# A change to a kernel

A Trainium2 kernel in Tile. Each change is traced through the code before it is run; then its result is given, and at the end why.

## The inputs

From the reference program:

~~~python
D_MODEL = 1024
BATCH = 1
SEQ = 256
DEPTH = 2
CHUNK = 64
Q_BLOCK = 128
EPS = 1e-6
ROPE_THETA = 10000.0
A_HEADS = D_MODEL // 128
A_DK = 64
A_DV = 64
B_HEADS = D_MODEL // 128
B_DH = 64
C_DH = 64
C_DV = 2 * C_DH
C_HEADS = D_MODEL // C_DV
N_GROUPS = 4
EXPERTS_PER_GROUP = 8
TOP_K_IN_GROUP = 2
D_EXPERT = D_MODEL // 2
N_EVEN = (DEPTH + 1) // 2
N_ODD = DEPTH // 2
_EVEN_COLS = (A_HEADS * A_DK, A_HEADS * A_DK, A_HEADS * A_DV, A_HEADS * A_DV,
              B_HEADS * B_DH, B_HEADS * B_DH, B_HEADS * B_DH, B_HEADS)
EVEN_IN = sum(_EVEN_COLS)
EVEN_SPLITS = tuple(int(c) for c in np.cumsum(_EVEN_COLS)[:-1])
EVEN_OUT = A_HEADS * A_DV + B_HEADS * B_DH
ODD_IN = C_HEADS * (2 * C_DH + 2 * C_DH + C_DV)
ODD_OUT = C_HEADS * C_DV
kernel_name = 'hybrid_hgrn2_fox_diffattn_hmoe'
~~~

The reference program's inputs, by name, type and shape:

~~~text
x: float32 [1, 256, 1024]
positions: int32 [1, 256]
hgrn_lb_logits: float32 [2, 512]
norm_mix: float32 [2, 1024]
norm_ffn: float32 [2, 1024]
even_w_in: float32 [1, 1024, 3592]
even_w_out: float32 [1, 1024, 1024]
fox_f_bias: float32 [1, 8]
hgrn_out_norm: float32 [1, 64]
fox_q_norm: float32 [1, 64]
fox_k_norm: float32 [1, 64]
odd_w_in: float32 [1, 1024, 3072]
odd_w_out: float32 [1, 1024, 1024]
diff_q_norm: float32 [1, 64]
diff_k_norm: float32 [1, 64]
diff_lambda_q1: float32 [1, 64]
diff_lambda_k1: float32 [1, 64]
diff_lambda_q2: float32 [1, 64]
diff_lambda_k2: float32 [1, 64]
diff_subln: float32 [1, 128]
moe_router_group: float32 [2, 1024, 4]
moe_router_expert: float32 [2, 4, 1024, 8]
moe_w_gate: float32 [2, 4, 8, 1024, 512]
moe_w_up: float32 [2, 4, 8, 1024, 512]
moe_w_down: float32 [2, 4, 8, 512, 1024]
~~~

## The kernel

This version passes the check below. Parts that the changes do not touch are left out, as marked.

~~~python
import math
from contextlib import ExitStack
import concourse.bass as bass
import concourse.tile as tile
from concourse import mybir
from concourse._compat import with_exitstack
F32 = mybir.dt.float32
F32R = mybir.dt.float32r
I32 = mybir.dt.int32
U32 = mybir.dt.uint32
AF = mybir.ActivationFunctionType
ALU = mybir.AluOpType
AX = mybir.AxisListType
PSUM = bass.MemoryType.PSUM
P = 128
D = 1024
S = 256
NT = S // P
KD = D // P
FE = 512
NE = 32
CAP = 32
NEXTRA = 2 * S // CAP
EPS = 1e-6
NEG = -1e30
LAMBDA_INIT = 0.8 - 0.6 * math.exp(-0.3)
SLOTS = 22
SPLIT = (5, 6)
# ... lines 29 to 31 left out
C_TRI, C_CM, C_LVL, C_SEL, C_IOTA, C_INV = 134, 262, 390, 582, 646, 902
C_E, C_G, C_PAD, C_SUM, C_N = 934, 966, 998, 1038, 1070
V_GM, V_GR, V_GF, V_LB, V_HG, V_SUB, V_LAM, V_FB = 0, 16, 32, 48, 56, 57, 58, 62
V_FQ, V_FK, V_DQ, V_DK, V_N = 70, 71, 72, 136, 200
def _pi2():
    out, rest = [6.28125], 2.0 * math.pi - 6.28125
    for q in (2.0 ** -17, 2.0 ** -27):
        out.append(math.floor(rest / q) * q)
        rest -= out[-1]
    return out + [rest]
PI2 = _pi2()
class Slots:
    def __init__(self, nc, pool, chunks, n, reserve):
        self.nc, self.pool, self.chunks, self.n = nc, pool, chunks, n
        self.live, self.reserve = 0, reserve
        self.issued, self.taken = [], 0
    def tile(self, dt=F32):
        return self.pool.tile([P, 2048], dt, name="w", tag="w", bufs=self.n)
    def alloc(self, dt=F32):
        assert self.reserve > 0
        self.reserve -= 1
        self.live += 1
        return self.tile(dt)
    def hold(self):
        t = self.alloc()
        self.nc.gpsimd.memset(t[:, 0:1], 0.0)
        return t
    def halves(self):
        t = self.hold()
        return t[:, 0:1024], t[:, 1024:2048]
    def free(self, n=1, keep=0):
        self.live -= n
        self.reserve += keep
        self.pump()
    def pump(self, most=1000):
        while most > 0 and self.live + self.reserve < self.n and len(self.issued) < len(self.chunks):
            src, k = self.chunks[len(self.issued)]
            w = self.tile().rearrange("p (k f) -> p k f", k=k)
            self.nc.sync.dma_start(out=w, in_=src)
            self.issued.append(w)
            self.live += 1
            most -= 1
    def take(self):
        self.taken += 1
        return self.issued[self.taken - 1]
class Banks:
    def __init__(self, a, b):
        self.t = (a, b)
    def __getitem__(self, i):
        return self.t[i[1]][i[0], i[2]]
@with_exitstack
def hybrid_kernel(ctx: ExitStack, tc: tile.TileContext, x, pos, vec, wr, wbf, const,
                  w_in0, w_out0, w_in1, w_out1, w_gate, w_up, w_down, out):
    nc = tc.nc
    V, A, G, T = nc.vector, nc.scalar, nc.gpsimd, nc.tensor
    cst = ctx.enter_context(tc.tile_pool(name="cst", bufs=1))
    ring = ctx.enter_context(tc.tile_pool(name="ring", bufs=SLOTS))
    sc = ctx.enter_context(tc.tile_pool(name="sc", bufs=2))
    ps = ctx.enter_context(tc.tile_pool(name="ps", bufs=2, space=PSUM))
    n_small = [0]
    def s2(shape):
        return sc.tile(shape, F32, name="s2", tag="s2", bufs=5)
    def sm(shape, dt=F32):
        n_small[0] += 1
        few = math.prod(shape[1:]) <= 8
        return sc.tile(shape, dt, name=f"sm{n_small[0]}", tag="few" if few else "sm", bufs=16 if few else 7)
    def pa(shape):
        return ps.tile(shape, F32, name="pa", tag="pa", bufs=4)
    def pb(shape):
        return ps.tile(shape, F32, name="pb", tag="pb", bufs=2)
    def pc():
        return Banks(*[ps.tile([P, 512], F32, name="pc", tag="pc", bufs=2) for _ in range(2)])
    h = cst.tile([P, NT, D], F32, name="h")
    ct = cst.tile([P, C_N], F32, name="ct")
    vt = cst.tile([P, V_N], F32, name="vt")
    posi = cst.tile([P, NT], I32, name="posi")
    wrt = cst.tile([P, KD, 40], F32, name="wrt")
    own = cst.tile([P, 512], F32, name="own")
# ... lines 110 to 112 left out
    RA = cst.tile([P, NT, NE], F32, name="RA")
    CW = cst.tile([P, NT, NE], F32, name="CW")
    tab = cst.tile([1, 2 * NEXTRA + 1], I32, name="tab")
    wbh = cst.tile([P, 2, KD, 8], F32R, name="wbh")
    rsm = cst.tile([P, NT], F32, name="rsm")
# ... lines 118 to 130 left out
    def cols(w, j):
        v = w.rearrange("(k p) f -> p k f", p=P)
        return [(v[:, 4 * a:4 * a + 4, 512 * j:512 * j + 512], 4) for a in range(2)]
    def cols_T(w, j):
        v = w.rearrange("(k p) f -> p k f", p=P)
        return [(v[:, :, 512 * j + 256 * a:512 * j + 256 * a + 256], 8) for a in range(2)]
    def rows(w, j):
        v = w.rearrange("(k p) c -> p k c", p=P)
        return [(v[:, 2 * j:2 * j + 2, :], 2)]
# ... lines 140 to 142 left out
    def experts(l):
        r = []
        for e in range(NE):
            i = l * NE + e
            r += [(v[i][:, 4 * a:4 * a + 4, :], 4) for v in (gate_v, up_v) for a in range(2)]
            r += [(down_v[i][:, :, 512 * a:512 * a + 512], 4) for a in range(2)]
        return r
# ... lines 150 to 161 left out
    R = Slots(nc, ring, chunks, SLOTS, RES0)
# ... lines 163 to 166 left out
    nc.sync.dma_start(out=posi, in_=pos)
    def router(l):
        nc.sync.dma_start(out=wrt, in_=wr[:, l])
        G.tensor_tensor(out=wrt, in0=wrt, in1=vt[:, V_GR + 8 * l:V_GR + 8 * l + 8].unsqueeze(2).broadcast_to([P, KD, 40]),
                        op=ALU.mult)
    router(0)
    R.pump()
    def rstd_of(dst, ssq, n):
        A.activation(out=dst, in_=ssq, func=AF.Ln, scale=1.0 / n, bias=eps)
        return A.activation(out=dst, in_=dst, func=AF.Exp, scale=-0.5)
# ... lines 177 to 190 left out
    def norm_factors():
        for t in range(NT):
            ss = sm([P, 2])
            for n in range(2):
                c = slice(512 * n, 512 * n + 512)
                junk = s2([P, 512])
                A.activation(out=junk, in_=h[:, t, c], func=AF.Square, accum_out=ss[:, n:n + 1])
            rs = rsm[:, t:t + 1]
            V.tensor_tensor(out=rs, in0=ss[:, 0:1], in1=ss[:, 1:2], op=ALU.add)
            rstd_of(rs, rs, D)
    def mm3(out, lhsT, rhs, start, stop):
        T.matmul(out=out, lhsT=lhsT[0], rhs=rhs[0], start=start, stop=False)
        T.matmul(out=out, lhsT=lhsT[0], rhs=rhs[1], start=False, stop=False)
        return T.matmul(out=out, lhsT=lhsT[1], rhs=rhs[0], start=False, stop=stop)
    class Weights:
        def __init__(self, n, slots):
            self.n, self.free = n, slots
            self.ready, self.rest = [], []
            self.ahead()
        def ahead(self):
            while self.n > 0 and self.free > 0:
                self.n -= 1
                self.free -= 1
# ... lines 214 to 227 left out
        def next(self):
            self.ahead()
            return self.ready.pop(0)
        def done(self):
            self.free += 1
            R.free(1, keep=1 if self.n > 0 else 0)
    def proj_tok(uT, W):
        pts = [pa([P, 512]) for _ in range(NT)]
        def part(t, k, w):
            W.last = mm3(pts[t], uT(k, t * P, (t + 1) * P), [x[:, k % 2, :] for x in w], k == 0, k == KD - 1)
# ... lines 238 to 244 left out
        for t in range(NT):
            for k in range(4, 8):
                part(t, k, w[k // 2 - 2])
                if t == 1 and k % 2 == 1:
                    W.done()
        return pts
    def proj_T(uT, W):
        pt = pa([P, 2, S])
        for m in range(2):
            hi, lo = W.next()
            for k in range(KD):
                mm3(pt[:, m, :], (hi[:, k, :], lo[:, k, :]), uT(k), k == 0, k == KD - 1)
            W.done()
        return pt
    def keep_busy(n):
        pt = pb([P, 512])
        for _ in range(n):
            last = T.matmul(out=pt, lhsT=ident, rhs=ct[:, 0:512], start=True, stop=True)
        return last
    def head_norm(pt, t):
        pv = pt.rearrange("p (n d) -> p n d", d=64)
        sq = s2([P, 8, 64])
        A.activation(out=sq, in_=pv, func=AF.Square, scale=rsm[:, t:t + 1])
        ss = sm([P, 8])
        V.tensor_reduce(out=ss, in_=sq, axis=AX.X, op=ALU.add)
        rs = sm([P, 8])
        rstd_of(rs, ss, 64)
        V.tensor_scalar(out=rs, in0=rs, scalar1=rsm[:, t:t + 1], scalar2=None, op0=ALU.mult)
        qn = s2([P, 8, 64])
        V.tensor_tensor(out=qn, in0=pv, in1=rs.unsqueeze(2).broadcast_to([P, 8, 64]), op=ALU.mult)
        return qn
    def transpose_heads(qn, dst, t, gain=None):
        pt = pb([P, 4, P])
        q2 = qn.rearrange("p n d -> p (n d)")
        for m in range(4):
            T.transpose(out=pt[:, m, :], in_=q2[:, m * P:(m + 1) * P], identity=ident)
        if gain is None:
            A.copy(out=dst[:, :, t * P:(t + 1) * P], in_=pt)
        else:
            A.mul(out=dst[:, :, t * P:(t + 1) * P], in_=pt, mul=gain)
    def scores(qT, kT, m, L, bias0, bias1):
        pt = pc()
        for q, k, o in ((slice(0, P), slice(0, P), slice(0, P)), (slice(P, S), slice(0, S), slice(P, P + S))):
            for hp in range(2):
                r = slice(64 * hp, 64 * hp + 64)
                T.matmul(out=pt[:, hp, o], lhsT=qT[r, m, q], rhs=kT[r, m, k], start=True, stop=True, tile_position=(64 * hp, 0))
        mx = sm([P, 4])
        for hp in range(2):
# ... lines 293 to 298 left out
        V.tensor_scalar(out=nm, in0=mx, scalar1=-1.0, scalar2=None, op0=ALU.mult)
# ... lines 300 to 307 left out
        V.reciprocal(out=rc, in_=sums)
        return rc
    def p_transposed(probs, PT):
        pt = pc()
        for i, pr in enumerate(probs):
            for b in range(3):
                T.transpose(out=pt[:, i, b * P:(b + 1) * P], in_=pr[:, b * P:(b + 1) * P], identity=ident)
        A.copy(out=PT[:, 0, :], in_=pt[:, 0, 0:384])
        V.tensor_copy(out=PT[:, 1, :], in_=pt[:, 1, 0:384])
    def apply_probs(ot, v0, v1, p0, p1):
        n = range(len(ot))
        for i in n:
            T.matmul(out=ot[i][:, 0:P], lhsT=v0[i], rhs=p0[i][:, 0:P], start=True, stop=True)
        for i in n:
            T.matmul(out=ot[i][:, P:S], lhsT=v0[i], rhs=p0[i][:, P:S], start=True, stop=False)
        for i in n:
            T.matmul(out=ot[i][:, P:S], lhsT=v1[i], rhs=p1[i], start=False, stop=True)
    def maps():
        x = [R.hold() for _ in range(3)]
        PT = [w[:, 768 * i:768 * i + 768].rearrange("p (n c) -> p n c", n=2) for w in x[0:2] for i in range(2)]
        Ls = [[x[2][:, 384 * (2 * i + j):384 * (2 * i + j) + 384] for j in range(2)] for i in range(2)]
        Ls.append([w[:, 1536:1920] for w in x[0:2]])
        return PT, Ls
    class OutProj:
        def __init__(self, W):
            self.acc = [pc(), Banks(pa([P, 512]), pa([P, 512]))]
            self.W = W
        def mm(self, t, n, k, start, stop):
            o, w = self.o
            return mm3(self.acc[t][:, n, :], [a[:, k, t * P:(t + 1) * P] for a in o],
                       [a[:, 0, 512 * n:512 * n + 512] for a in w], start, stop)
        def block(self, o, k, start):
            self.o = o, self.W.next()
            for t in range(NT):
                for n in range(2):
                    self.mm(t, n, k, start, False)
            self.W.done()
        def first(self, o):
            for k in range(4):
                self.block(o, k, k == 0)
            R.free(1)
        def second(self, o):
            for k in range(2):
                self.block(o, k, False)
            self.w = [(o, self.W.next()) for _ in range(2)]
        def finish(self, t, n):
            for k in range(2):
                self.o = self.w[k]
                m = self.mm(t, n, 2 + k, False, k == 1)
            c = slice(512 * n, 512 * n + 512)
            V.tensor_tensor(out=h[:, t, c], in0=h[:, t, c], in1=self.acc[t][:, n, :], op=ALU.add)
            return m
        def done(self):
            for _ in range(2):
                self.W.done()
            R.free(1)
    def even():
        v4 = lambda a: a.rearrange("p (m t) -> p m t", m=4)
        uT, ia, iv = transposed(vt[:, V_GM:V_GM + 8])
        W = Weights(36, SPLIT[0])
        with tc.issue_after(ia.ins):
            norm_factors()
        pr = pb([P, S])
        for t in range(NT):
            T.matmul(out=pr[:, t * P:(t + 1) * P], lhsT=rsm[:, t:t + 1].broadcast_to([P, P]), rhs=ident, start=True,
                     stop=True)
        A.copy(out=RB, in_=pr)
# ... lines 375 to 378 left out
        e2 = sm([P, 2, 4])
        with tc.issue_after(ia.ins), tc.issue_after(iv.ins):
            lbl = vt[:, V_LB:V_LB + 8].rearrange("p (r m) -> p r m", r=2)
            V.tensor_tensor(out=m_, in0=lbl[:, 0, :], in1=lbl[:, 1, :], op=ALU.max)
# ... lines 383 to 415 left out
        for m2 in range(2):
# ... lines 417 to 420 left out
            V.tensor_tensor(out=Aq[:, c, :], in0=q[:, c, :], in1=f[:, c, :], op=ALU.mult)
        with tc.issue_after(last.ins):
            A.preload_act_table_set(SET6)
        pf = pb([8, S])
# ... lines 425 to 429 left out
        V.tensor_tensor(out=z, in0=pf, in1=RB[0:8], op=ALU.mult)
        V.tensor_scalar(out=z, in0=z, scalar1=vt[0:8, V_FB:V_FB + 1], scalar2=None, op0=ALU.add)
        V.scalar_tensor_tensor(out=az, in0=z, scalar=-1.0, in1=z, op0=ALU.mult, op1=ALU.min)
        A.activation(out=az, in_=az, func=AF.Exp)
        A.activation(out=az, in_=az, func=AF.Ln, bias=one[0:8])
        V.scalar_tensor_tensor(out=z, in0=z, scalar=0.0, in1=az, op0=ALU.min, op1=ALU.subtract)
        V.tensor_tensor_scan(out=ncum, data0=one[0:8].broadcast_to([8, S]), data1=z, initial=0.0, op0=ALU.mult,
                             op1=ALU.subtract)
        Tcur = [f_]
        Toff = [0]
        def diag_level(i, rhs):
            pt = pc()
            for m in range(4):
                for t in range(NT):
                    for b in range(4):
                        c = slice(t * P + 32 * b, t * P + 32 * b + 32)
                        for hp in range(2):
                            r = slice(64 * hp, 64 * hp + 64)
                            T.matmul(out=pt[32 * b:32 * b + 32, hp, (2 * m + t) * 32:(2 * m + t) * 32 + 32],
                                     lhsT=B[r, m, c], rhs=rhs[r, m, c], start=True, stop=True,
                                     tile_position=(64 * hp, 32 * b))
            mask = ct[:, C_LVL + 32 * i:C_LVL + 32 * i + 32].bitcast(I32)
            for hp in range(2):
                V.copy_predicated(out=D32[:, hp, :, :], mask=mask.unsqueeze(1).broadcast_to([P, 8, 32]),
                                  data=pt[:, hp, 0:256].rearrange("p (x t) -> p x t", t=32))
        def double(hh):
            x_ = 1024 // (2 * hh)
            av = Aq_.rearrange("p (x two r) -> p x two r", two=2, r=hh)
            bv = B_.rearrange("p (x two r) -> p x two r", two=2, r=hh)
            tv = Tcur[0].rearrange("p (x two) -> p x two", two=2)
            V.tensor_tensor(out=av[:, :, 1, :], in0=av[:, :, 1, :], in1=tv[:, :, 0:1].broadcast_to([P, x_, hh]),
                            op=ALU.mult)
            V.tensor_tensor(out=bv[:, :, 0, :], in0=bv[:, :, 0, :], in1=tv[:, :, 1:2].broadcast_to([P, x_, hh]),
                            op=ALU.mult)
            nt = Ts[:, Toff[0]:Toff[0] + x_]
            Toff[0] += x_
            V.tensor_tensor(out=nt, in0=tv[:, :, 0], in1=tv[:, :, 1], op=ALU.mult)
            Tcur[0] = nt
        def level32():
            pt = pc()
            for m in range(4):
                for t in range(NT):
                    for c2 in range(2):
                        c = t * P + 64 * c2
                        for hp in range(2):
                            r = slice(64 * hp, 64 * hp + 64)
                            T.matmul(out=pt[64 * c2:64 * c2 + 32, hp, (2 * m + t) * 32:(2 * m + t) * 32 + 32],
                                     lhsT=B[r, m, c:c + 32], rhs=Aq[r, m, c + 32:c + 64], start=True, stop=True,
                                     tile_position=(64 * hp, 64 * c2))
            for hp in range(2):
                for c2 in range(2):
# ... lines 481 to 484 left out
        def level64():
            pt = pc()
            for m in range(4):
                for t in range(NT):
                    c = t * P
                    for hp in range(2):
                        r = slice(64 * hp, 64 * hp + 64)
                        T.matmul(out=pt[0:64, hp, (2 * m + t) * 64:(2 * m + t) * 64 + 64],
                                 lhsT=B[r, m, c:c + 64], rhs=Aq[r, m, c + 64:c + P], start=True, stop=True,
                                 tile_position=(64 * hp, 0))
            for hp in range(2):
                src = pt[0:64, hp, :].rearrange("p (m t x) -> p m t x", m=4, t=2)
                A.copy(out=STh[hp][0:64, :, 64:P], in_=src[:, :, 0, :])
                A.copy(out=ST1[0:64, hp, :, 64:P], in_=src[:, :, 1, :])
        def level128():
            pt = pc()
            for m in range(4):
                for hp in range(2):
                    r = slice(64 * hp, 64 * hp + 64)
                    T.matmul(out=pt[:, hp, m * P:(m + 1) * P], lhsT=B[r, m, 0:P], rhs=Aq[r, m, P:S],
                             start=True, stop=True)
            for hp in range(2):
                A.copy(out=STh[hp][:, :, P:S], in_=pt[:, hp, :].rearrange("p (m x) -> p m x", m=4))
# ... lines 508 to 518 left out
        V.tensor_scalar(out=gq, in0=vt[:, V_FQ:V_FQ + 1], scalar1=0.125, scalar2=None, op0=ALU.mult)
# ... lines 520 to 528 left out
        def softmax(m):
            L = Ls[m % 3]
# ... lines 531 to 550 left out
        for t, pt in enumerate(proj_tok(uT, W)):
            A.mul(out=va[:, t, :], in_=pt, mul=rsm[:, t:t + 1])
        oA, oB = (tuple(v4(a[:, 1024 * i:1024 * i + 1024]) for i in range(2)) for a in [R.alloc(F32R), R.alloc(F32R)])
        def pv(m, v, s0, s1):
            ot = pb([P, S])
            c = [slice((2 * m + hp) * 64, (2 * m + hp) * 64 + 64) for hp in range(2)]
            apply_probs([ot[64 * hp:64 * hp + 64] for hp in range(2)], [v[:, 0, i] for i in c], [v[:, 1, i] for i in c],
                        [s0(hp) for hp in range(2)], [s1(hp) for hp in range(2)])
            return ot
# ... lines 560 to 570 left out
        for t, pt in enumerate(proj_tok(uT, W)):
            A.mul(out=vb[:, t, :], in_=pt, mul=rsm[:, t:t + 1])
        R.free(2)
        for m in range(4):
# ... lines 575 to 589 left out
        op = OutProj(W)
        op.first(oB)
        R.free(1)
        op.second(oA)
        return op
    def rope_tables():
        posf = sm([P, NT])
        V.tensor_copy(out=posf, in_=posi)
        ang = sm([P, NT, 32])
        V.tensor_tensor(out=ang, in0=ct[:, C_INV:C_INV + 32].unsqueeze(1).broadcast_to([P, NT, 32]),
                        in1=posf.unsqueeze(2).broadcast_to([P, NT, 32]), op=ALU.mult)
        turns = sm([P, NT, 32])
        V.tensor_scalar(out=turns, in0=ang, scalar1=1.0 / (2.0 * math.pi), scalar2=None, op0=ALU.mult)
        V.tensor_scalar(out=turns, in0=turns, scalar1=12582912.0, scalar2=None, op0=ALU.add)
        V.tensor_scalar(out=turns, in0=turns, scalar1=12582912.0, scalar2=None, op0=ALU.subtract)
        for c in PI2:
            V.scalar_tensor_tensor(out=ang, in0=turns, scalar=-c, in1=ang, op0=ALU.mult, op1=ALU.add)
        V.tensor_scalar(out=ang, in0=ang, scalar1=3.141592, scalar2=-3.141592, op0=ALU.min, op1=ALU.max)
        sin = sm([P, NT, 32])
        cos = sm([P, NT, 32])
        A.activation(out=sin, in_=ang, func=AF.Sin)
        A.activation(out=cos, in_=ang, func=AF.Sin, scale=0.5)
        V.tensor_tensor(out=cos, in0=cos, in1=cos, op=ALU.mult)
        V.tensor_scalar(out=cos, in0=cos, scalar1=-2.0, scalar2=1.0, op0=ALU.mult, op1=ALU.add)
        for i, (off, scale) in enumerate(((V_DQ, 0.125), (V_DK, 1.0))):
            gv = vt[:, off:off + 64].rearrange("p (a b) -> p a b", a=2).unsqueeze(1).broadcast_to([P, NT, 2, 32])
            for j, tr in enumerate((cos, sin)):
                dst = rope_t[:, 2 * i + j].rearrange("p t (a b) -> p t a b", a=2)
                G.tensor_tensor(out=dst, in0=gv, in1=tr.unsqueeze(2).broadcast_to([P, NT, 2, 32]), op=ALU.mult)
                if scale != 1.0:
                    G.tensor_scalar(out=dst, in0=dst, scalar1=scale, scalar2=None, op0=ALU.mult)
    def odd():
        uT, ia, _ = transposed(vt[:, V_GM + 8:V_GM + 16])
        W = Weights(32, SPLIT[1])
        with tc.issue_after(ia.ins):
            norm_factors()
        lamv = vt[0:64, V_LAM:V_LAM + 4].rearrange("p (a b) -> p a b", b=2)
        pr = sm([64, 2])
        V.tensor_tensor(out=pr, in0=lamv[:, :, 0], in1=lamv[:, :, 1], op=ALU.mult)
        pl = pb([P, 2])
        T.matmul(out=pl, lhsT=ct[0:64, C_ONE:C_ONE + 1].broadcast_to([64, P]), rhs=pr, start=True, stop=True)
# ... lines 631 to 633 left out
        V.tensor_scalar(out=nlam, in0=el[:, 1:2], scalar1=el[:, 0:1], scalar2=-LAMBDA_INIT, op0=ALU.subtract,
                        op1=ALU.add)
        subl = sm([P, 1])
        V.tensor_scalar(out=subl, in0=vt[:, V_SUB:V_SUB + 1], scalar1=1.0 - LAMBDA_INIT, scalar2=None, op0=ALU.mult)
        km = s2([P, 3, P])
        V.memset(km[:, 1, :], 0.0)
        for i in (0, 2):
            V.tensor_copy(out=km[:, i, :].rearrange("p (a b) -> p a b", a=2),
                          in_=ct[:, C_KM:C_KM + 2].unsqueeze(2).broadcast_to([P, 2, 64]))
        kmf = km.rearrange("p a b -> p (a b)")
        v4 = lambda a: a.rearrange("p (m t) -> p m t", m=4)
        qT = [v4(a) for a in R.halves()]
        kT = [v4(a) for a in R.halves()]
        vv = [a.rearrange("p (t c) -> p t c", t=NT) for a in R.halves()]
        PT, Ls = maps()
        def rope(pt, i, t):
            qn = head_norm(pt, t)
            a = s2([P, 8, 2, 32])
            b = s2([P, 8, 2, 32])
            q4 = qn.rearrange("p n (a d) -> p n a d", a=2)
            cgt, sgt = (rope_t[:, 2 * i + j, t, :].unsqueeze(1).broadcast_to([P, 8, 64]) for j in range(2))
            V.tensor_tensor(out=a.rearrange("p n a d -> p n (a d)"), in0=qn, in1=cgt, op=ALU.mult)
            G.tensor_tensor(out=b.rearrange("p n a d -> p n (a d)"), in0=qn, in1=sgt, op=ALU.mult)
            V.tensor_tensor(out=q4[:, :, 0, :], in0=a[:, :, 0, :], in1=b[:, :, 1, :], op=ALU.subtract)
            V.tensor_tensor(out=q4[:, :, 1, :], in0=a[:, :, 1, :], in1=b[:, :, 0, :], op=ALU.add)
            return qn
        def soft(hd):
            L = Ls[hd % 3]
            rc = scores(qT[hd // 4], kT[hd // 4], hd % 4, L, lambda hp: kmf[:, 0:P], lambda hp: kmf[:, P:384])
            V.tensor_scalar(out=rc[:, 2:4], in0=rc[:, 2:4], scalar1=nlam, scalar2=None, op0=ALU.mult)
            for t in range(NT):
                c = slice(0, P) if t == 0 else slice(P, P + S)
                V.tensor_scalar(out=L[1][:, c], in0=L[1][:, c], scalar1=rc[:, 2 + t:3 + t], scalar2=None,
                                op0=ALU.mult)
                V.scalar_tensor_tensor(out=L[0][:, c], in0=L[0][:, c], scalar=rc[:, t:t + 1], in1=L[1][:, c],
                                       op0=ALU.mult, op1=ALU.add)
            return L[0]
        def head_out(hd):
            ot = pb([P, S])
            c = slice((hd % 4) * P, (hd % 4) * P + P)
            v = vv[hd // 4]
            pt_ = PT[hd // 2][:, hd % 2, :]
            apply_probs([ot], [v[:, 0, c]], [v[:, 1, c]], [pt_[:, 0:S]], [pt_[:, S:384]])
            sq = s2([P, S])
            A.activation(out=sq, in_=ot, func=AF.Square)
            o = s2([P, S])
            V.tensor_scalar(out=o, in0=ot, scalar1=subl, scalar2=None, op0=ALU.mult)
            pn = pb([P, S])
            T.matmul(out=pn, lhsT=one.broadcast_to([P, P]), rhs=sq, start=True, stop=True)
            rs = s2([P, S])
            rstd_of(rs, pn, P)
            V.tensor_tensor(out=o, in0=o, in1=rs, op=ALU.mult)
            hi, lo = (a[:, hd % 4, :] for a in o_[hd // 4])
            A.copy(out=hi, in_=o)
            V.tensor_tensor(out=lo, in0=o, in1=hi.bitcast(F32), op=ALU.subtract)
        def heads_in(half, i):
            for t, pt in enumerate(proj_tok(uT, W)):
                transpose_heads(rope(pt, i, t), (qT, kT)[i][half], t)
        def values(half):
            for t, pt in enumerate(proj_tok(uT, W)):
                A.mul(out=vv[half][:, t, :], in_=pt, mul=rsm[:, t:t + 1])
        def probs(pair, step, *args):
            p = [soft(2 * pair), soft(2 * pair + 1)]
            step(*args)
            with tc.issue_after(W.last.ins):
                p_transposed(p, PT[pair])
        heads_in(0, 0)
        heads_in(0, 1)
        probs(0, heads_in, 1, 0)
        probs(1, heads_in, 1, 1)
        probs(2, values, 0)
        p_transposed([soft(6), soft(7)], PT[3])
        R.free(2, keep=2)
        for half in range(2):
            if half == 1:
                values(1)
            if half == 0:
                o_ = [tuple(v4(a[:, 1024 * i:1024 * i + 1024]) for i in range(2))
                      for a in [R.alloc(F32R), R.alloc(F32R)]]
            for hd in range(4 * half, 4 * half + 4):
                head_out(hd)
        R.free(6, keep=1)
        op = OutProj(W)
        op.first(o_[0])
        op.second(o_[1])
        return op
    def moe(l, op):
        gain = vt[:, V_GF + 8 * l:V_GF + 8 * l + 8]
        hk = h.rearrange("p t (q k) -> p t k q", k=KD)
        work = [R.alloc()]
        hT = work[0].rearrange("p (t k q) -> p t k q", t=NT, k=KD)
        OH = sc.tile([P, NT, 4, CAP], F32, name="OH", tag="OH", bufs=1)
        Am = sm([P, NT, NE])
        Er = ct[:, C_E:C_E + NE]
        ss = [sm([P, 2]) for _ in range(NT)]
        def turn(t, n):
            c = slice(512 * n, 512 * n + 512)
            pt = pb([P, 4, P])
            for k in range(4):
                last = T.transpose(out=pt[:, k, :], in_=h[:, t, 512 * n + P * k:512 * n + P * k + P], identity=ident)
            a = A.copy(out=hT[:, t, 4 * n:4 * n + 4, :], in_=pt)
            junk = s2([P, 512])
            if (t, n) == (1, 1):
                V.tensor_tensor_reduce(out=junk, in0=h[:, t, c], in1=h[:, t, c], scale=1.0, scalar=0.0, op0=ALU.mult,
                                       op1=ALU.add, accum_out=ss[t][:, n:n + 1])
            else:
                with tc.issue_after(a.ins):
                    A.activation(out=junk, in_=h[:, t, c], func=AF.Square, accum_out=ss[t][:, n:n + 1])
            if n == 1:
                rs = rsm[:, t:t + 1]
                V.tensor_tensor(out=rs, in0=ss[t][:, 0:1], in1=ss[t][:, 1:2], op=ALU.add)
                rstd_of(rs, rs, D)
            return last
        pls = []
        def logits(t, n):
            if n == 0:
                pls.append(pa([P, 40]))
            for k in range(4 * n, 4 * n + 4):
                last = T.matmul(out=pls[t], lhsT=hT[:, t, k, :], rhs=wrt[:, k, :], start=k == 0, stop=k == KD - 1)
            return last
        def choose(t, pl):
            lg = sm([P, 40])
            V.scalar_tensor_tensor(out=lg, in0=pl, scalar=rsm[:, t:t + 1], in1=ct[:, C_PAD:C_PAD + 40], op0=ALU.mult, op1=ALU.add)
            gv = sm([P, 8])
            gi = sm([P, 8], U32)
            gf = sm([P, 1])
            V.max(out=gv, in_=lg[:, 0:8])
            V.max_index(out=gi, in_max=gv, in_values=lg[:, 0:8])
            V.tensor_copy(out=gf, in_=gi[:, 0:1])
            el = sm([P, NE])
            V.tensor_scalar(out=el, in0=ct[:, C_G:C_G + NE], scalar1=gf, scalar2=NEG, op0=ALU.not_equal, op1=ALU.mult)
            V.tensor_tensor(out=el, in0=el, in1=lg[:, 8:40], op=ALU.add)
            ev = sm([P, 8])
            ei = sm([P, 8], U32)
            ef = sm([P, 2])
            V.max(out=ev, in_=el)
            V.max_index(out=ei, in_max=ev, in_values=el)
            V.tensor_copy(out=ef, in_=ei[:, 0:2])
            o1 = sm([P, NE])
            V.tensor_scalar(out=o1, in0=Er, scalar1=ef[:, 0:1], scalar2=None, op0=ALU.is_equal)
            V.scalar_tensor_tensor(out=Am[:, t, :], in0=Er, scalar=ef[:, 1:2], in1=o1, op0=ALU.is_equal, op1=ALU.add)
            return lg, gv, ev, ef, o1
        def rank(t):
            pr = pa([P, NE])
            if t > 0:
                T.matmul(out=pr, lhsT=one.broadcast_to([P, P]), rhs=Am[:, 0, :], start=True, stop=False)
            T.matmul(out=pr, lhsT=tri, rhs=Am[:, t, :], start=t == 0, stop=True)
            V.tensor_tensor(out=RA[:, t, :], in0=pr, in1=Am[:, t, :], op=ALU.mult)
            slots_of(t, 0)
        def weigh(t, lg, gv, ev, ef, o1):
            ge = sm([P, 4])
            sg = sm([P, 1])
            V.tensor_scalar(out=ge, in0=lg[:, 0:4], scalar1=gv[:, 0:1], scalar2=None, op0=ALU.subtract)
            A.activation(out=ge, in_=ge, func=AF.Exp, accum_out=sg)
            w2 = sm([P, 2])
            V.tensor_tensor(out=w2[:, 1:2], in0=ev[:, 1:2], in1=ev[:, 0:1], op=ALU.subtract)
            A.activation(out=w2[:, 1:2], in_=w2[:, 1:2], func=AF.Exp)
            V.tensor_scalar(out=w2[:, 0:1], in0=w2[:, 1:2], scalar1=1.0, scalar2=sg, op0=ALU.add, op1=ALU.mult)
            V.reciprocal(out=w2[:, 0:1], in_=w2[:, 0:1])
            V.tensor_tensor(out=w2[:, 1:2], in0=w2[:, 1:2], in1=w2[:, 0:1], op=ALU.mult)
            V.tensor_scalar(out=CW[:, t, :], in0=Er, scalar1=ef[:, 1:2], scalar2=w2[:, 1:2], op0=ALU.is_equal,
                            op1=ALU.mult)
            V.scalar_tensor_tensor(out=CW[:, t, :], in0=o1, scalar=w2[:, 0:1], in1=CW[:, t, :], op0=ALU.mult,
                                   op1=ALU.add)
        def slots_of(t, qd):
            V.tensor_tensor(out=OH[:, t], in0=RA[:, t, 4 * qd:4 * qd + 4].unsqueeze(2).broadcast_to([P, 4, CAP]),
                            in1=ct[:, C_IOTA:C_IOTA + CAP].unsqueeze(1).broadcast_to([P, 4, CAP]), op=ALU.is_equal)
        def count():
            pn = pb([NE, 2])
            for t in range(NT):
                T.matmul(out=pn[:, 0:1], lhsT=Am[:, t, :], rhs=one, start=t == 0, stop=t == NT - 1)
            cnt = sm([NE, 1])
            V.tensor_copy(out=cnt, in_=pn[:, 0:1])
            more = sm([NE, S // CAP])
            V.tensor_scalar(out=more, in0=ct[0:NE, C_IOTA + CAP - 1:C_IOTA + S:CAP], scalar1=cnt, scalar2=None,
                            op0=ALU.is_lt)
            xe = sm([NE, 1])
            V.tensor_reduce(out=xe, in_=more, axis=AX.X, op=ALU.add)
            T.matmul(out=pn[:, 1:2], lhsT=tri[0:NE, 0:NE], rhs=xe, start=True, stop=True)
            cs = sm([NE, 1])
            V.tensor_copy(out=cs, in_=pn[:, 1:2])
            past = sm([NE, NEXTRA])
            V.tensor_scalar(out=past, in0=ct[0:NE, C_IOTA:C_IOTA + NEXTRA], scalar1=cs, scalar2=None, op0=ALU.is_gt)
            px = pb([1, 64])
            T.matmul(out=px[:, 0:NEXTRA], lhsT=ct[0:NE, C_ONE:C_ONE + 1], rhs=past, start=True, stop=True)
            T.matmul(out=px[:, NEXTRA:2 * NEXTRA], lhsT=xe, rhs=past, start=True, stop=True)
            T.matmul(out=px[:, 2 * NEXTRA:2 * NEXTRA + 1], lhsT=ct[0:NE, C_ONE:C_ONE + 1], rhs=xe, start=True,
                     stop=True)
            tabf = sm([1, 2 * NEXTRA + 1])
            V.tensor_copy(out=tabf, in_=px[:, 0:2 * NEXTRA + 1])
            off = tabf[:, NEXTRA:2 * NEXTRA]
            V.tensor_tensor(out=off, in0=ct[0:1, C_IOTA:C_IOTA + NEXTRA], in1=off, op=ALU.subtract)
            V.tensor_scalar(out=off, in0=off, scalar1=float(CAP), scalar2=None, op0=ALU.mult)
            V.tensor_copy(out=tab, in_=tabf)
        gb = gain.unsqueeze(2)
        def buffers(qd):
            w = work[qd % 2]
            return w[:, 0:1024].rearrange("p (k s) -> p k s", k=KD), w[:, 1024:2048]
        def chosen(qd):
            og = s2([P, NT, 4 * CAP])
            for t in range(NT):
                if qd > 0:
                    slots_of(t, qd)
                v = V.tensor_scalar(out=og[:, t, :], in0=OH[:, t].rearrange("p e s -> p (e s)"),
                                    scalar1=rsm[:, t:t + 1], scalar2=None, op0=ALU.mult)
            return og, v
        def inputs(xg, og, n):
            pt = pb([P, 4, P])
            for k in range(4):
                for t in range(NT):
                    T.matmul(out=pt[:, k, :], lhsT=hk[:, t, 4 * n + k, :], rhs=og[:, t, :], start=t == 0,
                             stop=t == NT - 1)
            V.tensor_tensor(out=xg[:, 4 * n:4 * n + 4, :], in0=pt, in1=gb[:, 4 * n:4 * n + 4].broadcast_to([P, 4, P]),
                            op=ALU.mult)
        def gather(qd):
            xg = buffers(qd)[0]
            og, _ = chosen(qd)
            for n in range(2):
                inputs(xg, og, n)
            return xg
        def scatter_rows(qd):
            Sm = s2([P, S])
            pt = pb([P, S])
            for t in range(NT):
                ow = s2([P, 4, 32])
                G.tensor_tensor(out=ow, in0=OH[:, t],
                                in1=CW[:, t, 4 * qd:4 * qd + 4].unsqueeze(2).broadcast_to([P, 4, CAP]), op=ALU.mult)
                T.transpose(out=pt[:, t * P:(t + 1) * P], in_=ow.rearrange("p e s -> p (e s)"), identity=ident)
            A.copy(out=Sm, in_=pt)
            return Sm
        silu = [None]
        def hidden(*gp):
            tp = pb([P, 4, 64])
            for i, g in enumerate(gp):
                gs = s2([P, 4, P])
                A.copy(out=gs, in_=g.rearrange("p (f k) -> p k f", k=4))
                c, r = (slice(0, 64), sel) if len(gp) == 1 else (slice(32 * i, 32 * i + 32), ct[:, C_SUM:C_SUM + 32])
                for k in range(4):
                    T.matmul(out=tp[:, k, c], lhsT=gs[:, k, :], rhs=r, start=True, stop=True)
            hid = sc.tile([P, 4, 32], F32, name="hid", tag="hid", bufs=2)
            silu[0] = A.activation(out=hid, in_=tp[:, :, 0:32], func=AF.Silu)
            V.tensor_tensor(out=hid, in0=hid, in1=tp[:, :, 32:64], op=ALU.mult)
            return hid
        def extra(iv):
            e = nc.values_load(tab[:, bass.ds(iv, 1)], min_val=0, max_val=NE - 1)
            off = nc.values_load(tab[:, bass.ds(iv + NEXTRA, 1)], min_val=0, max_val=S - CAP)
            xg = s2([P, KD, 32])
            pt = pb([P, KD, 32])
            oh = sm([P, NT, 32])
            og = sm([P, NT, 32])
            for t in range(NT):
                V.tensor_tensor(out=oh[:, t, :], in0=RA[:, t, bass.ds(e, 1)].broadcast_to([P, 32]),
                                in1=ct[:, bass.ds(off + C_IOTA, 32)], op=ALU.is_equal)
                V.tensor_scalar(out=og[:, t, :], in0=oh[:, t, :], scalar1=rsm[:, t:t + 1], scalar2=None, op0=ALU.mult)
            for k in range(KD):
                for t in range(NT):
                    T.matmul(out=pt[:, k, :], lhsT=hk[:, t, k, :], rhs=og[:, t, :], start=t == 0, stop=t == NT - 1)
            V.tensor_tensor(out=xg, in0=pt, in1=gb.broadcast_to([P, KD, 32]), op=ALU.mult)
            pt = pb([32, S])
            Sm = s2([32, S])
            for t in range(NT):
                V.tensor_tensor(out=oh[:, t, :], in0=oh[:, t, :], in1=CW[:, t, bass.ds(e, 1)].broadcast_to([P, 32]),
                                op=ALU.mult)
                T.transpose(out=pt[:, t * P:(t + 1) * P], in_=oh[:, t, :], identity=ident)
            A.copy(out=Sm, in_=pt)
            gp = pa([P, 512])
            wb = [work[1][:, 512 * i:512 * i + 512] for i in range(2)]
            for x_, wx in enumerate((w_gate, w_up)):
                wv = wx.rearrange("l g e d f -> (l g e d) f")[bass.ds(e * D + l * NE * D, D), :]
                wv = wv.rearrange("(p k) f -> p k f", k=KD)
                for k in range(KD):
                    nc.gpsimd.dma_start(out=wb[k % 2], in_=wv[:, k, :])
                    j = 2 * x_ + k // 4
                    T.matmul(out=gp[32 * j:32 * j + 32, :], lhsT=xg[:, k, :], rhs=wb[k % 2], start=k % 4 == 0,
                             stop=k % 4 == 3, tile_position=(0, 32 * j))
            hid = hidden(gp)
            wv = w_down.rearrange("l g e d f -> (l g e d) f")[bass.ds(e * FE + l * NE * FE, FE), :]
            wv = wv.rearrange("(p k) f -> p k f", k=4)
            dp = pa([P, 256])
            for k in range(4):
                for n in range(2):
                    nc.gpsimd.dma_start(out=wb[n], in_=wv[:, k, 512 * n:512 * n + 512])
                    for j in (2 * n, 2 * n + 1):
                        T.matmul(out=dp[32 * j:32 * j + 32, :], lhsT=hid[:, k, :],
                                 rhs=wb[n][:, 256 * (j % 2):256 * (j % 2) + 256], start=k == 0, stop=k == 3,
                                 tile_position=(0, 32 * j))
            ys = s2([32, 512])
            for n in range(2):
                for j in range(2):
                    V.tensor_copy(out=ys[:, 256 * j:256 * j + 256], in_=dp[64 * n + 32 * j:64 * n + 32 * j + 32, :])
                for t in range(NT):
                    T.matmul(out=y[t][:, n, :], lhsT=Sm[:, t * P:(t + 1) * P], rhs=ys, start=False, stop=False)
        last = op.finish(0, 0)
        for step, t, n in ((op.finish, 0, 1), (turn, 0, 0), (op.finish, 1, 0), (turn, 0, 1), (logits, 0, 0),
                           (op.finish, 1, 1), (turn, 1, 0), (logits, 0, 1), (logits, 1, 0), (turn, 1, 1),
                           (lambda t, n: keep_busy(1), 1, 1), (logits, 1, 1), (lambda t, n: keep_busy(3), 1, 1)):
            with tc.issue_after(last.ins):
                last = step(t, n)
        op.done()
        picks = [choose(t, pls[t]) for t in range(NT)]
        with tc.issue_after(last.ins):
            for t in range(NT):
                rank(t)
        def first():
            xg = buffers(0)[0]
            og, v = chosen(0)
            gp = [pa([P, 512]) for _ in range(2)]
            w = [R.take() for _ in range(4)]
            for n in range(2):
                inputs(xg, og, n)
                for x_ in range(2):
                    for k in range(4):
                        gi = T.matmul(out=gp[x_][32 * k:32 * k + 32, :], lhsT=xg[:, 4 * n + k, 0:CAP],
                                      rhs=w[2 * x_ + n][:, k, :], start=n == 0, stop=n == 1, tile_position=(0, 32 * k))
                    R.free(1)
            with tc.issue_after(gi.ins), tc.issue_after(v.ins):
                for t in range(NT):
                    weigh(t, *picks[t])
                count()
                return xg, scatter_rows(0), gp
        xg, Sm, gp0 = first()
        y = [pc(), Banks(pa([P, 512]), pa([P, 512]))]
        def scatter(qd, ys, n):
            for t in range(NT):
                T.matmul(out=y[t][:, n, :], lhsT=Sm[:, t * P:(t + 1) * P], rhs=ys[:, n * 512:(n + 1) * 512],
                         start=qd == 0, stop=qd == 7)
        def finish_y(n):
            for t in range(NT):
                c = slice(n * 512, (n + 1) * 512)
                V.tensor_tensor(out=h[:, t, c], in0=h[:, t, c], in1=y[t][:, n, :], op=ALU.add)
                if l == 1:
                    nc.sync.dma_start(out=out[t * P:(t + 1) * P, c], in_=h[:, t, c])
        spare = 0
        for qd in range(8):
            if qd == 4:
                n_extra = nc.values_load(tab[:, 2 * NEXTRA:2 * NEXTRA + 1], min_val=0, max_val=NEXTRA)
                with tc.If(n_extra > 0):
                    with tc.For_i(0, n_extra, 1) as iv:
                        extra(iv)
            if qd == 7 and l == 0:
                spare = RES1 - 2
            ys = buffers(qd)[1]
            for es in range(4):
                last = qd == 7 and es == 3
                if qd == 0 and es == 0:
                    hid = hidden(*gp0)
                else:
                    w = [R.take() for _ in range(4)]
                    gp = pa([P, 512])
                    for kk in range(4):
                        for j in range(4):
                            T.matmul(out=gp[32 * j:32 * j + 32, :], lhsT=xg[:, 4 * (j % 2) + kk, 32 * es:32 * es + 32],
                                     rhs=w[j][:, kk, :], start=kk == 0, stop=kk == 3, tile_position=(0, 32 * j))
                    R.free(4, keep=min(spare, 4))
                    spare -= min(spare, 4)
                    hid = hidden(gp)
                if l == 0 and qd == 0 and es == 0:
                    with tc.issue_after(silu[0].ins):
                        rope_tables()
                    router(1)
                w = [R.take() for _ in range(2)]
                dp = pa([P, 256])
                def down(js):
                    for k in range(4):
                        for j in js:
                            T.matmul(out=dp[32 * j:32 * j + 32, :], lhsT=hid[:, k, :],
                                     rhs=w[j // 2][:, k, 256 * (j % 2):256 * (j % 2) + 256], start=k == 0, stop=k == 3,
                                     tile_position=(0, 32 * j))
                    for j in js:
                        (V.tensor_copy if j % 2 else A.copy)(out=ys[32 * es:32 * es + 32, 256 * j:256 * j + 256],
                                                             in_=dp[32 * j:32 * j + 32, :])
                if not last:
                    down(range(4))
                    R.free(2, keep=1 if qd == 0 and es == 0 else 0)
                else:
                    for n in range(2):
                        down((2 * n, 2 * n + 1))
                        scatter(qd, ys, n)
                        finish_y(n)
                    R.free(2)
                if es == 2 and qd == 0:
                    work.append(R.alloc())
                if es == 2 and qd < 7:
                    nxt = gather(qd + 1), scatter_rows(qd + 1)
            if qd < 7:
                for n in range(2):
                    scatter(qd, ys, n)
                xg, Sm = nxt
        R.free(2, keep=2 if l == 0 else 0)
        if l == 0:
            with tc.issue_after(silu[0].ins):
                A.preload_act_table_set(SET6)
    for l, mixer in enumerate((even, odd)):
        moe(l, mixer())
def _consts():
    import numpy as np
    c = np.zeros((P, C_N), np.float32)
    i = np.arange(P)
    c[:, C_ID:C_ID + P] = np.eye(P)
    c[:, C_EPS] = EPS
    c[:, C_ONE] = 1
    c[:64, C_HP] = 1
    c[64:, C_HP + 1] = 1
    c[:64, C_KM + 1] = NEG
    c[:, C_TRI:C_TRI + P] = i[:, None] <= i[None, :]
    c[:, C_CM:C_CM + P] = np.where(i[None, :] <= i[:, None], 0.0, NEG)
    s, t = i % 32, np.arange(32)
    c[:, C_LVL:C_LVL + 32] = s[:, None] == t[None, :]
    for n, hh in enumerate((1, 2, 4, 8, 16)):
        m = ((s[:, None] // (2 * hh) == t[None, :] // (2 * hh)) & (s[:, None] // hh % 2 == 0)
             & (t[None, :] // hh % 2 == 1))
        c[:, C_LVL + 32 * (n + 1):C_LVL + 32 * (n + 2)] = m
    j = np.arange(64)
    c[:, C_SEL:C_SEL + 64] = (i[:, None] // 64 == j[None, :] // 32) & (i[:, None] % 32 == j[None, :] % 32)
    c[:, C_SUM:C_SUM + 32] = i[:, None] % 32 == t[None, :]
    c[:, C_IOTA:C_IOTA + 256] = 1 + np.arange(256)
    c[:, C_INV:C_INV + 32] = (10000.0 ** (-np.arange(32) / 32)).astype(np.float32)
    c[:, C_E:C_E + NE] = np.arange(NE)
    c[:, C_G:C_G + NE] = np.arange(NE) // 8
    c[:, C_PAD + 4:C_PAD + 8] = NEG
    return c
def _layout(inp):
    import numpy as np
    g = lambda n: np.asarray(inp[n])
    v = np.zeros((P, V_N), np.float32)
    for l in range(2):
        v[:, V_GM + 8 * l:V_GM + 8 * l + 8] = g("norm_mix")[l].reshape(KD, P).T
        v[:, V_GR + 8 * l:V_GR + 8 * l + 8] = g("norm_ffn")[l].reshape(KD, P).T
        v[:, V_GF + 8 * l:V_GF + 8 * l + 8] = g("norm_ffn")[l].reshape(P, KD)
    v[:, V_LB:V_LB + 8] = g("hgrn_lb_logits").reshape(2, 4, P).transpose(2, 0, 1).reshape(P, 8)
    v[:, V_HG] = np.tile(g("hgrn_out_norm")[0], 2)
    v[:, V_SUB] = g("diff_subln")[0]
    for n, name in enumerate(("q1", "k1", "q2", "k2")):
        v[:64, V_LAM + n] = g("diff_lambda_" + name)[0]
    v[:8, V_FB] = g("fox_f_bias")[0]
    v[:, V_FQ] = np.tile(g("fox_q_norm")[0], 2)
    v[:, V_FK] = np.tile(g("fox_k_norm")[0], 2)
    v[:, V_DQ:V_DQ + 64] = g("diff_q_norm")[0]
    v[:, V_DK:V_DK + 64] = g("diff_k_norm")[0]
    wr = np.zeros((2, D, 40), np.float32)
    wr[:, :, 0:4] = g("moe_router_group")
    wr[:, :, 8:40] = g("moe_router_expert").transpose(0, 2, 1, 3).reshape(2, D, NE)
    w0 = g("even_w_in")[0]
    arrays = {
        "x": g("x")[0],
        "pos": g("positions")[0].reshape(NT, P).T,
        "vec": v,
        "wr": wr.reshape(2, KD, P, 40).transpose(2, 0, 1, 3),
        "wbf": w0[:, 3584:3592].reshape(KD, P, 8).transpose(1, 0, 2),
        "const": _consts(),
        "w_in0": w0, "w_out0": g("even_w_out")[0], "w_in1": g("odd_w_in")[0], "w_out1": g("odd_w_out")[0],
        "w_gate": g("moe_w_gate"), "w_up": g("moe_w_up"), "w_down": g("moe_w_down"),
    }
    return {k: np.ascontiguousarray(a) for k, a in arrays.items()}
def kernel(**inputs):
    import concourse.bacc as bacc
    import numpy as np
    from concourse.bass_utils import run_bass_kernel_spmd
    nc = bacc.Bacc("TRN2", target_bir_lowering=False, num_devices=1)
    arrays = _layout(inputs)
    args = [nc.dram_tensor(k, a.shape, mybir.dt.from_np(a.dtype), kind="ExternalInput").ap()
            for k, a in arrays.items()]
    out = nc.dram_tensor("out", (S, D), F32, kind="ExternalOutput").ap()
    with tile.TileContext(nc) as tc:
        hybrid_kernel(tc, *args, out)
    r = run_bass_kernel_spmd(nc, [arrays], core_ids=[0])
    return np.asarray(r.results[0]["out"]).reshape(1, S, D)
~~~

## The check

Each version is built for the chip and then run in the instruction-level simulator with its race detector on. The run must end, and the outputs must be finite and agree with the reference within bounds. A version can fail by a data race, a semaphore race, a deadlock, NaN or inf, wrong values, a read of memory that it has not written, or a refusal by the build. The simulator fills memory that was never written with NaN and refuses most reads of bytes that still belong to an earlier tile. Tile gives a tile its slot at its first write; tiles of one tag take their slots in the order in which the code first writes them, while other ready work may be reordered; a deadlock over slots is found when the kernel is built. The race detector takes semaphore waits and drains, with what follows from them, as order. Queue order serves between TensorE's matmuls and transposes, except in the row-tile case below; on another engine it does not order a compute instruction's write after an earlier compute instruction's read, whatever the distance. It also counts as data races, when nothing orders them, two engines on one PSUM bank and 32-partition quadrant, reads included; two matmuls from different row tiles of one tiling mode into one bank and quadrant; and two Pool instructions in which different Q7 cores both read or both write the same 16 partitions, the cores being counted from each operand's start partition. A wait on an engine's compute instruction covers its earlier compute instructions. Most reads of SBUF or PSUM bytes last written under another tensor's name are refused, padding included.

## Change 1, to the kernel above

~~~diff
--- before.py
+++ after.py
@@ -834,9 +834,9 @@
             for t in range(NT):
                 if qd > 0:
                     slots_of(t, qd)
-                v = V.tensor_scalar(out=og[:, t, :], in0=OH[:, t].rearrange("p e s -> p (e s)"),
-                                    scalar1=rsm[:, t:t + 1], scalar2=None, op0=ALU.mult)
-            return og, v
+                V.tensor_scalar(out=og[:, t, :], in0=OH[:, t].rearrange("p e s -> p (e s)"),
+                                scalar1=rsm[:, t:t + 1], scalar2=None, op0=ALU.mult)
+            return og
         def inputs(xg, og, n):
             pt = pb([P, 4, P])
             for k in range(4):
@@ -847,7 +847,7 @@
                             op=ALU.mult)
         def gather(qd):
             xg = buffers(qd)[0]
-            og, _ = chosen(qd)
+            og = chosen(qd)
             for n in range(2):
                 inputs(xg, og, n)
             return xg
@@ -936,22 +936,18 @@
                 rank(t)
         def first():
             xg = buffers(0)[0]
-            og, v = chosen(0)
+            og = chosen(0)
             gp = [pa([P, 512]) for _ in range(2)]
             w = [R.take() for _ in range(4)]
             for n in range(2):
                 inputs(xg, og, n)
                 for x_ in range(2):
                     for k in range(4):
-                        gi = T.matmul(out=gp[x_][32 * k:32 * k + 32, :], lhsT=xg[:, 4 * n + k, 0:CAP],
-                                      rhs=w[2 * x_ + n][:, k, :], start=n == 0, stop=n == 1, tile_position=(0, 32 * k))
+                        T.matmul(out=gp[x_][32 * k:32 * k + 32, :], lhsT=xg[:, 4 * n + k, 0:CAP],
+                                 rhs=w[2 * x_ + n][:, k, :], start=n == 0, stop=n == 1, tile_position=(0, 32 * k))
                     R.free(1)
-            with tc.issue_after(gi.ins), tc.issue_after(v.ins):
-                for t in range(NT):
-                    weigh(t, *picks[t])
-                count()
-                return xg, scatter_rows(0), gp
-        xg, Sm, gp0 = first()
+            return xg, gp
+        xg, gp0 = first()
         y = [pc(), Banks(pa([P, 512]), pa([P, 512]))]
         def scatter(qd, ys, n):
             for t in range(NT):
@@ -987,23 +983,20 @@
                     R.free(4, keep=min(spare, 4))
                     spare -= min(spare, 4)
                     hid = hidden(gp)
-                if l == 0 and qd == 0 and es == 0:
-                    with tc.issue_after(silu[0].ins):
-                        rope_tables()
-                    router(1)
                 w = [R.take() for _ in range(2)]
                 dp = pa([P, 256])
                 def down(js):
                     for k in range(4):
                         for j in js:
-                            T.matmul(out=dp[32 * j:32 * j + 32, :], lhsT=hid[:, k, :],
-                                     rhs=w[j // 2][:, k, 256 * (j % 2):256 * (j % 2) + 256], start=k == 0, stop=k == 3,
-                                     tile_position=(0, 32 * j))
+                            m = T.matmul(out=dp[32 * j:32 * j + 32, :], lhsT=hid[:, k, :],
+                                         rhs=w[j // 2][:, k, 256 * (j % 2):256 * (j % 2) + 256], start=k == 0,
+                                         stop=k == 3, tile_position=(0, 32 * j))
                     for j in js:
                         (V.tensor_copy if j % 2 else A.copy)(out=ys[32 * es:32 * es + 32, 256 * j:256 * j + 256],
                                                              in_=dp[32 * j:32 * j + 32, :])
+                    return m
                 if not last:
-                    down(range(4))
+                    m = down(range(4))
                     R.free(2, keep=1 if qd == 0 and es == 0 else 0)
                 else:
                     for n in range(2):
@@ -1011,6 +1004,15 @@
                         scatter(qd, ys, n)
                         finish_y(n)
                     R.free(2)
+                if qd == 0 and es == 0:
+                    with tc.issue_after(m.ins), tc.issue_after(silu[0].ins):
+                        for t in range(NT):
+                            weigh(t, *picks[t])
+                        count()
+                        Sm = scatter_rows(0)
+                        if l == 0:
+                            rope_tables()
+                            router(1)
                 if es == 2 and qd == 0:
                     work.append(R.alloc())
                 if es == 2 and qd < 7:
~~~

### Trace

1. The hunks, in order.
- Hunks 1 and 2: `chosen` returns only `og`; `gather` follows. No instruction changes.
- Hunk 3: `first` loses its `issue_after(gi.ins)`/`issue_after(v.ins)` block with `weigh`, `count`, `scatter_rows(0)`. Touches tags `few`, `sm`, `s2`, `pb`, tiles `CW`, `tab`, `OH`.
- Hunk 4: `rope_tables()` and `router(1)` leave their place after `hidden(*gp0)`; `down` returns its last matmul `m`.
- Hunk 5: at `qd == 0, es == 0`, after `down`, the block `weigh`, `count`, `scatter_rows(0)`, `rope_tables`, `router(1)` runs under `issue_after(m.ins)` and `issue_after(silu[0].ins)`.

2. Names. `Sm` is now a local of `moe`, assigned at `qd=0, es=0`. `scatter` reads it first in `if qd < 7: scatter(qd, ys, n)` after `es=3`. `m` is set because `last` is false at `qd=0`. Both are bound in time.

3. Named tiles. `CW` is written in `weigh`, read first by `scatter_rows(0)` on the next lines. `OH` (bufs=1) holds quad 0 from `rank`; it is next overwritten by `slots_of(t, 1)` in `gather(1)` at `es == 2`, after `scatter_rows(0)` at `es == 0`. `tab` is written in `count`, read at `qd == 4`. `router(1)` overwrites `wrt` after the `logits` matmuls of layer 0 in program order, a dependency that Tile tracks. All writes precede their reads.

4. Order edges. The block adds edges to `m` for TensorE work (`count` matmuls, transposes) and to the Silu for ScalarE work (Exp, `A.copy(out=Sm)`, Sin). Does `m` or the Silu depend on anything in the block? Silu needs `tp`, `gs`, `gp0`; `m` needs `hid`, `w`, `dp`. None reads `CW`, `tab` or `Sm`. The removed edges were ordering hints; data waits come from Tile. A cycle could only come through slots, taken next.

5. Tag `sm`, bufs=7. Large tiles in `moe`: `Am`; per `choose`: `lg`, `el`, `o1`. Live until `weigh`: `lg`, `o1` twice, plus `Am` until `count`: 5. Between `choose` and the new block, `rank`, `first`, `hidden`, `down` call no `sm`. In `count`: `past` [32,16] and `tabf` [1,33] are `sm`. `rope_tables`: `ang`, `turns`, `sin`, `cos`, 4 at once. The sequence of writes on this tag is the old one: choose, count, rope. Every earlier tile is released by readers written before.

6. Tag `few`, bufs=16. `choose` takes `gv, gi, gf, ev, ei, ef`: 12 for two tokens tiles; `gv, ev, ef` stay, 6. `ss` 2 are dead after `turn`. `weigh` adds 3 per call, `count` adds `cnt, more, xe, cs`, rope adds `posf`. The held 6 plus 3 is 9 of 16, and no `few` tile is written between `choose` and `weigh`.

7. Tag `pb`, bufs=2. New order: `inputs` pt, pt; `tp` of `hidden`; `pn`, `px`; scatter `pt`; `tp` at `es=1`. `pn` is last read by `V.tensor_copy(out=cs, ...)`; `px` is written after `past`, which follows `cs`. `tp` was released by `V.tensor_tensor(out=hid, ...)`. At most two are live. Scatter `pt` needs the slot of `pn`, free after `cs`.

8. Tag `pa`, bufs=4. `y[1]` has two `pa` tiles, first written in `scatter` at the end of `qd=0`. At `es=0`: `gp0` 2, `dp` 1. Later: `gp`, `dp`, plus `y[1]` 2 makes 4. The moved block takes no `pa` tile.

9. Tag `s2`, bufs=5. Old order: `og0`, `ow`, `ow`, `Sm0`, `gs`, `gs`, `gs`(es1), `gs`(es2), `og1`, `ow`, `ow`, `Sm1`, `gs`(es3), scatter. New order: `og0`, `gs`, `gs`, `ow`, `ow`, `Sm0`, `gs`(es1), `gs`(es2), `og1`, `ow`, `ow`, `Sm1`, `gs`(es3), scatter. `Sm0` lives until scatter of quad 0. Slots come from the free pool, so the count of live tiles decides: at `es=2..3`, `Sm0`, `Sm1`, `og1`, `ow`, `gs` is at most 5, and `og1`, `ow` are released by earlier-written readers. `Sm0` is now held across 7 later writes instead of 9. In `extra` at `qd == 4`: `Sm` of quad 4, `xg`, `Sm`, `gs`, `ys` is 5, with `gs` dead; the diff leaves this alone.

10. Slot order against the new edges. Can a tile of `es=1` wait on the block while the block waits on `es=1`? `tp`(es1) on `pb` is written after scatter `pt`, which needs `ow`, `CW`, `weigh`, whose Exp follows the Silu of `es=0`. The block's inputs are `picks`, `Am`, `OH`, `ct`, `posi`, `vt`, all written earlier in the program. Every edge points backward in program order, so no cycle forms.

11. `silu[0]` at the block is the Silu of `hidden(*gp0)`, the latest. `router(1)` is now inside both contexts: its DMA is on `nc.sync` and its multiply on GpSimd, neither the engine of `m` nor of the Silu, so no edge is added.

12. ScalarE tables. New run: Silu, `A.copy` of `ys`, Exp, Exp twice, copy, Sin, Silu. Exp now follows Silu. The Trainium skill, "ScalarE: Activation LUTs", warns that a function missing from the active set gives wrong values without a fault, and states that the compiler back end places a load before each activation that needs one. The old code already switched Exp, Silu, Sin, Silu without an explicit load, so automatic loads are in use; the explicit `preload_act_table_set(SET6)` comes after the last Silu and is untouched. The activation functions used in the kernel do not grow.

13. GpSimd neighbours. New run: `ow` twice, rope `G.tensor_tensor`/`G.tensor_scalar`, `router` multiply, then `ow` of quad 1. All operands start at partition 0 and span 128 partitions, so each core keeps its own 16 partitions. `hidden` and `down` issue nothing on GpSimd, so the order there is as before.

14. PSUM pairs. `pn` is read by VectorE only, `px` likewise, scatter `pt` by ScalarE after transposes; each has its own bank while it is live. In `down`, `V.tensor_copy` and `A.copy` read different quadrants `32*j` of `dp`. `count` matmuls with 32-row `lhsT` now follow `down` matmuls, but into another bank than `dp`.

15. Ring. `R.take`, `R.free`, `R.alloc` calls keep their number and order. The sync queue's `router(1)` DMA moves behind two more pumps; for its data it waits on old `logits` reads.

16. Weighing. No certain fault was found. The riskiest new accesses are `scatter_rows(0)` reading `OH` and `CW` late, closed by `if qd == 0 and es == 0` preceding `gather(qd + 1)` at `es == 2`, and the longer life of `picks` on `sm` and `few`, closed by the counts 5 of 7 and 9 of 16. A residual risk is a slot deadlock from the scheduler's reordering. The version is expected to pass.

Verdict before the run: it passes the check (chance of passing: 88 in 100).

### Result

The version passed the check.

## Why change 1 passed

A near version deadlocked:

~~~text
DeadlockException: Deadlock detected!
Tile w_4754 (needed by I-4755, InstDMACopy from kernel.py::70) is waiting for a slot of tag 'w' (without tag= or offset=, a tile's tag is its name) of pool 'ring' (bufs=22); all of that tag's slots are held by w_4472, w_4474, w_4493, w_4495, w_4497, w_4499, w_4532, w_4534, w_4564, w_4566, w_4619, w_4621, w_4623, w_4625, w_4658, w_4660, w_4690, w_4692, w_4715, w_4717, w_4719, w_4721.
If the tiles on a line above must be live at the same time, raise bufs= for their tag or give some of them another tag.
  line 1099, in kernel: with tile.TileContext(nc) as tc:
~~~

From that version to this one:

~~~diff
--- before.py
+++ after.py
@@ -999,4 +999,10 @@
                     m = down(range(4))
                     R.free(2, keep=1 if qd == 0 and es == 0 else 0)
+                else:
+                    for n in range(2):
+                        down((2 * n, 2 * n + 1))
+                        scatter(qd, ys, n)
+                        finish_y(n)
+                    R.free(2)
                 if qd == 0 and es == 0:
                     with tc.issue_after(m.ins), tc.issue_after(silu[0].ins):
@@ -1008,10 +1014,4 @@
                             rope_tables()
                             router(1)
-                else:
-                    for n in range(2):
-                        down((2 * n, 2 * n + 1))
-                        scatter(qd, ys, n)
-                        finish_y(n)
-                    R.free(2)
                 if es == 2 and qd == 0:
                     work.append(R.alloc())
~~~

The weakest place was the ring count in `Slots`. `pump` issues a weight DMA only while `self.live + self.reserve < self.n`, so every `R.take()` must be freed once. This rule comes from the code. An ordinary expert takes 4 + 2 chunks and frees 4 + 2. That holds because the `else:` with its `R.free(2)` belongs to `if not last:`, and the new `if qd == 0 and es == 0:` block stands after it and makes no ring call.

In the near version the block sat between them, so `else:` bound to the new `if`. For 30 of a layer's 32 experts both `R.free(2, keep=...)` and `R.free(2)` ran, which freed 8 for 6 taken, and `pump` ran ahead of the real slots.

The message fits: a DMA tile, `w_4754`, waits on tag `w` with all 22 slots held. The holder ids cluster as 2, 4, 2, 2, 4, 2, 2, 4, the rhythm of `free(4)`, `free(2)`, `free(2)`. The blocked reader is not named. It likely needs an `R.alloc` tile written later in tag order. The build found the deadlock, so no program resulted. The repeated `scatter` and `finish_y` would also have spoiled the values (not run).

On a chip. No chip run of this version is shown, and a pass in the simulator leaves that open.

The trace in hindsight. Step 15 decided it: the `R.take`, `R.free` and `R.alloc` calls keep their number and order. It asserted this without quoting the `else:` that secures it, and step 16 ranked other risks higher. Step 15 is false in "behind two more pumps": only `R.free(2, keep=1 ...)` lies between the old and new place of `router(1)`, so it is one `pump` call. The counts of steps 5, 6 and 9 recount correctly (5 of 7, 9 of 16, 7 writes against 9). Step 5 overcounts in "4 at once": `turns` is last read before `sin` is written, so at most three of those `rope_tables` tiles need to be live together, which does no harm. Step 12 rested on table-load placement by the builder, which is not printed. The pass settles the slot-deadlock doubt of step 16 for this build; whether the simulator checks the active table set is not shown.

To carry over. When a new `if` block is inserted beside an existing `if`/`else` in a loop that keeps a hand-made slot count, check which `if` the `else` binds to. Then count takes against frees per trip for the first, a middle and the last iteration.
